# A change to a kernel

A Trainium2 kernel in raw Bass. Each change is traced through the code before it is run; then its result is given, and at the end why.

## The inputs

From the reference program:

~~~python
D_MODEL = 1024
BATCH = 1
SEQ = 512
DEPTH = 2
CHUNK = 64
N_META = 16
EPS = 1e-6
NEG_INF = -1e30
FFN_RESIDUAL = 0.5
D_FF = 2816
D_CONV = 512
CONV_WIDTH = 3
D_SSM = 512
SSM_GROUP = 16
SSM_GROUPS = D_SSM // SSM_GROUP
SSM_STATE = 64
DT_MIN = 0.001
DT_MAX = 0.1
D_IN_EVEN = 3 * D_CONV + D_SSM
D_MIX_EVEN = D_CONV + D_SSM
N_HEADS = 16
N_KV_HEADS = 4
Q_PER_KV = N_HEADS // N_KV_HEADS
HEAD_DIM = 64
D_QKV = (N_HEADS + 2 * N_KV_HEADS) * HEAD_DIM
WINDOW = 128
WINDOW_CHUNKS = WINDOW // CHUNK
N_EVEN = (DEPTH + 1) // 2
N_ODD = DEPTH // 2
kernel_name = 'hybrid_conv_s5_swa_macaron_trunk'
~~~

The reference program's inputs, by name, type and shape:

~~~text
x: float32 [1, 512, 1024]
meta_tokens: float32 [16, 1024]
norm_ff1: float32 [2, 1024]
ff1_w_gate: float32 [2, 1024, 2816]
ff1_w_up: float32 [2, 1024, 2816]
ff1_w_down: float32 [2, 2816, 1024]
norm_mix: float32 [2, 1024]
even_w_in: float32 [1, 1024, 2048]
conv_w: float32 [1, 3, 512]
ssm_lambda_re: float32 [1, 32, 64]
ssm_lambda_im: float32 [1, 32, 64]
ssm_log_step: float32 [1, 32]
ssm_b_re: float32 [1, 32, 64, 16]
ssm_b_im: float32 [1, 32, 64, 16]
ssm_c_re: float32 [1, 32, 16, 64]
ssm_c_im: float32 [1, 32, 16, 64]
ssm_d: float32 [1, 512]
glu_w: float32 [1, 512, 512]
glu_b: float32 [1, 512]
even_w_out: float32 [1, 1024, 1024]
attn_w_qkv: float32 [1, 1024, 1536]
attn_q_norm: float32 [1, 64]
attn_k_norm: float32 [1, 64]
attn_sinks: float32 [1, 16]
attn_w_o: float32 [1, 1024, 1024]
norm_ff2: float32 [2, 1024]
ff2_w_gate: float32 [2, 1024, 2816]
ff2_w_up: float32 [2, 1024, 2816]
ff2_w_down: float32 [2, 2816, 1024]
~~~

## The kernel

This version passes the check below. Parts that the changes do not touch are left out, as marked.

~~~python
import math
from contextlib import ExitStack
import concourse.bass as bass
from concourse import mybir
F32 = mybir.dt.float32
F32R = mybir.dt.float32r
I32 = mybir.dt.int32
ALU = mybir.AluOpType
ACT = mybir.ActivationFunctionType
AX_X = mybir.AxisListType.X
P = 128
ARENA = 11300
BLK = 16
UNITW = BLK * P
def trunk_program(nc, a, out, stop=None):
# ... lines 16 to 29 left out
    NT = SEQ // P
    NH = a["attn_sinks"].shape[1]
    HD = a["attn_q_norm"].shape[1]
    NKV = (a["attn_w_qkv"].shape[2] // HD - NH) // 2
    QP = NH // NKV
# ... lines 35 to 38 left out
    NB = NT * NKV
# ... lines 40 to 43 left out
    FF = [(0, 0)]
# ... lines 45 to 49 left out
    ATT = (FF[2][0] + FU, FF[2][1] + FJ)
    WO = (ATT[0] + 2 + NKV, ATT[1] + 2 * NKV)
    FF.append((WO[0] + KD // 2, WO[1] + KD))
# ... lines 53 to 62 left out
    with ExitStack() as ctx:
# ... lines 64 to 72 left out
        raw = sb("raw", [P, 2, UNITW])
# ... lines 74 to 132 left out
        (q_hat, k_all, va, vs, vm, bias, s_all, pn_m, p_w, p_m, stat, toks, keyn, rq, nq, sink_t, dist) = carve(
            [2 * 2 * SEQ, NKV * KROW, NT * 256, NT * 256, NKV * 2 * P, 2 * 2 * 2 * KEYS, 2 * 4 * KEYS, 2 * P, 512, P, 2 * 3 * 4, 6 * 8, 3 * 20, 2 * 16, 3 * 16, NH, P + META])
        q_hat = q_hat.rearrange("p (b c t n) -> p b c t n", b=2, c=NC, t=2)
        k_all = k_all.rearrange("p (g n) -> p g n", g=NKV)
        va = va.rearrange("p (j n) -> p j n", j=NT)
        vs = vs.rearrange("p (j n) -> p j n", j=NT)
        vm = vm.rearrange("p (g c n) -> p g c n", g=NKV, c=2)
# ... lines 140 to 147 left out
        w3h, w3l = act_h[:, NT * 2:NT * 3, 0:512], act_l[:, NT * 2:NT * 3, 0:512]
        raw_landed = [sem("raw_landed0"), sem("raw_landed1")]
        wh_ready, wl_ready = sem("wh_ready"), sem("wl_ready")
        tile_full, tile_evac = sem("tile_full"), sem("tile_evac")
# ... lines 152 to 208 left out
        def _(pool):
# ... lines 210 to 226 left out
            pool.wait_ge(raw_landed[0], 32)
# ... lines 228 to 256 left out
            def exp_of(o, x):
# ... lines 258 to 274 left out
                tt(S(K2), S(KF), S(K1), ALU.subtract)
# ... lines 276 to 310 left out
            tt(S(T2), S(T2), S(T1), ALU.subtract)
# ... lines 312 to 318 left out
            tt(S(CS), S(T0), S(T1), ALU.subtract)
# ... lines 320 to 337 left out
            tt(S(T1), S(T1), S(T2), ALU.subtract)
# ... lines 339 to 341 left out
            def cmul(o_r, o_i, x_r, x_i, y_r, y_i, t0, t1, t2, t3):
# ... lines 343 to 346 left out
                tt(o_r, t0, t1, ALU.subtract)
# ... lines 348 to 363 left out
            tt(v3(bb4), v3(bb4), tmp5, ALU.subtract)
# ... lines 365 to 369 left out
            for hf in range(KC // 2):
# ... lines 371 to 384 left out
                while k < NCH - 1:
# ... lines 386 to 392 left out
                    tt(cv[:, :, k + 1:k + 1 + n], ta, tb, ALU.subtract)
# ... lines 394 to 408 left out
            def table(ft, x_a, row_a, x_b, row_b, lo, n, at):
# ... lines 410 to 420 left out
                tt(buf, buf, ptmp[:, 0:w], ALU.subtract)
# ... lines 422 to 477 left out
            tt(d0[:, 0:P], d1, d0[:, 0:P], ALU.subtract)
# ... lines 479 to 518 left out
            for g_ in range(2, NKV):
# ... lines 520 to 524 left out
        def _(sp):
            def load_unit(c, i, sources):
                wait(sp, wl_ready, c - 1 + 2 * i)
                for src, b0, nk in sources:
                    m = src.shape[2]
                    sp.dma_start(raw[:, c % 2, b0 * P:b0 * P + nk * m].rearrange("p (k m) -> p k m", k=nk), src).then_inc(raw_landed[c % 2], 16)
# ... lines 531 to 572 left out
            kv = slice(NH * HD, (NH + 2 * NKV) * HD)
            for n in range(2):
                load_unit(ATT[0] + n, 0, [(w_qkv[:, 4 * n + 2 * m:4 * n + 2 * m + 2, kv], 2 * m * 4, 2) for m in range(2)])
            with sp.Fori(0, NKV // 2) as i:
# ... lines 577 to 579 left out
            with sp.Fori(0, KD // 4) as i:
                for s in range(2):
                    two_column_tiles(w_o, WO[0], s, i)
# ... lines 583 to 593 left out
        def _(pe):
# ... lines 595 to 612 left out
            def x_job(u, j, pair, slot, blocks, col, m=None, new_unit=True):
                if new_unit:
                    pe.wait_ge(wl_ready, u + 1)
                wait(pe, tile_evac, j - 1)
# ... lines 617 to 621 left out
            def output_tile(d):
                pe.wait_ge(tile_evac, FF[3][1] + FJ - KD + d + 1)
# ... lines 624 to 638 left out
            def ffn(n, col):
                m = FFNORM[n]
                u0, j0 = FF[n]
                done = 0
                for part, nf in enumerate(PART):
                    def gate_up(i, m=None):
                        for s in range(2):
                            u, j = u0 + s + 2 * i, j0 + 2 * s + 4 * i
                            if m == 0 and s == 0:
                                first_job(col)
                                first_scale()
                                pe.wait_ge(wl_ready, 1)
# ... lines 651 to 661 left out
                    j0 += 2 * nf
                    done += nf
                    def down(i):
                        for s in range(2):
                            pe.wait_ge(wl_ready, u0 + s + 2 * i + 1)
                            pe.wait_ge(tile_evac, j0 + s + 2 * i - 1)
# ... lines 668 to 680 left out
                    j0 += KD
# ... lines 682 to 713 left out
            def u_chunks(i):
                pe.wait_ge(tile_evac, MIX[1] + in_at["u", i] + 1)
# ... lines 716 to 768 left out
            for p in range(4 * KC):
                stages(2 * p)
                if p % 2 == 0:
                    pe.wait_ge(wl_ready, MIX[0] + p // 2 + 1)
                pe.wait_ge(tile_evac, MIX[1] + p - 1)
# ... lines 774 to 789 left out
            pe.wait_ge(wl_ready, GLU[0] + 1)
# ... lines 791 to 799 left out
            for j in range(2):
                pe.wait_ge(tile_evac, GLU[1] + j - 1)
# ... lines 802 to 805 left out
            for j in range(2, KC):
                pe.wait_ge(tile_evac, GLU[1] + j - 1)
                glu_blocks(j, 0, KC).then_inc(tile_full, 1)
            for d in range(KD):
                if d % 2 == 0:
                    pe.wait_ge(wl_ready, WOUT[0] + d // 2 + 1)
                pe.wait_ge(tile_evac, WOUT[1] + d - 1)
# ... lines 813 to 826 left out
            u0, j0 = ATT
            KVW = 2 * NKV * HD
# ... lines 829 to 844 left out
            pe.wait_ge(wl_ready, u0 + 1)
# ... lines 846 to 850 left out
            pe.wait_ge(wl_ready, u0 + 2)
            for tile_at in token_tiles:
                key_value(1, *tile_at).then_inc(kv_full, 1)
            def query_part(g, t, half, sums=None):
                slot = (u0 + g) % 2
                if half == 0:
                    if t == 0:
                        pe.wait_ge(wl_ready, u0 + 2 + g + 1)
                    if g:
                        pe.wait_ge(tile_evac, j0 + 2 * g + t - 1)
                        if t == 1:
                            pe.wait_ge(hn_var, g)
                c0, width, _ = REAL
                for k in range(half * KD // 2, (half + 1) * KD // 2):
                    b = t * KD + k
                    for q, (w, x) in enumerate(((wh, xh), (wh, xl), (wl, xh))):
                        last = nc.tensor.matmul(ps[:, 2 + t, :], w[:, slot, b * P:(b + 1) * P], x[:, k, c0:c0 + width],
                                                start=(k == 0 and q == 0), stop=(k == KD - 1 and q == 2))
                    if sums is not None:
                        at = 2 * (k - half * KD // 2)
                        query_sums(sums, at, at + 2)
                if half:
                    last.then_inc(tile_full, 1)
            def query_sums(g, c0=0, c1=NC):
                if c0 == 0:
                    pe.wait_ge(hn_sq, 2 * g + 2)
                    pe.wait_ge(tile_evac, j0 + 2 * g + 2)
                for c in range(c0, c1):
                    last = nc.tensor.matmul(ps[:, 3, 2 * c:2 * c + 2], q_squares[:, c * P:(c + 1) * P], pair_ones[:, 0:P:HD], start=True, stop=True)
                if c1 == NC:
                    last.then_inc(hn_sum, 1)
            def keys_t():
                pe.wait_ge(key_ready, NT + 1)
                for b in range(2):
                    nc.tensor.transpose(ps[:, 1, b * META:(b + 1) * META], r[0:META, b * P:(b + 1) * P], ident[0:META, 0:META])
                    for t in range(NT):
                        at = t % 2 * 256 + b * P
                        last = nc.tensor.transpose(ps[:, 6 + b, t * P:(t + 1) * P], (t_a, t_c)[t // 2][:, at:at + P], ident[:])
                    last.then_inc(kt_full, 1)
            def scores(n):
                g, j = divmod(n, NT)
                if j == 0:
                    pe.wait_ge(qn_step, QSTEPS * (g + 1))
                    pe.wait_ge(kt_act, g // 2 + 1)
                    pe.wait_ge(kt_dve, 1 + (g + 1) // 2)
                wait(pe, s_evac, n)
                for c in range(2):
                    at = (2 * j + c) * CH
                    for hh in range(2):
                        rows = slice(hh * HD, (hh + 1) * HD)
                        q_in = q_hat[rows, g % 2, 2 * j + c, :, :].rearrange("p t n -> p (t n)")
                        o = ps[:, 4 + hh, c * KEYS:(c + 1) * KEYS]
                        nc.tensor.matmul(o[:, 0:P], q_in, k_all[rows, g, at:at + P], start=True, stop=True)
                        last = nc.tensor.matmul(o[:, P:KEYS], q_in, k_all[rows, g, CH + SEQ:CH + SEQ + META + 1], start=True, stop=True)
                last.then_inc(s_full, 1)
            def probs_t(n):
                pe.wait_ge(pn_ready, n + 1)
                wait(pe, pw_evac, n)
                wait(pe, pm_evac, n)
                for k in range(4):
                    nc.tensor.transpose(ps[:, 6, k * P:(k + 1) * P], (t_a, t_c)[n % 2][:, k * P:(k + 1) * P], ident[:])
                nc.tensor.transpose(ps[:, 7, 0:P], pn_m[:, n % 2, :], ident[:]).then_inc(pt_full, 1)
            def values(n):
                g, j = divmod(n, NT)
                pe.wait_ge(pm_evac, n + 1)
                pe.wait_ge(pw_evac, n + 1)
                wait(pe, ol_done, n - 1)
                for c, x in enumerate((vs, va)):
                    o = ps[:, n % 2, c * P:(c + 1) * P]
                    nc.tensor.matmul(o, vm[:, g, c, :], p_m, start=True, stop=False)
                    for hh in range(2):
                        last = nc.tensor.matmul(o[hh * HD:(hh + 1) * HD], x[:, j, g * HD:(g + 1) * HD], p_w[:, (2 * c + hh) * P:(2 * c + hh + 1) * P], start=False, stop=True)
                last.then_inc(o_full, 1)
            for t in range(2):
                for half in range(2):
                    query_part(0, t, half)
            keys_t()
            query_sums(0)
            query_part(1, 0, 0)
            query_part(1, 0, 1)
            scores(0)
            query_part(1, 1, 0)
            scores(1)
            query_part(1, 1, 1)
            def out_part(d, k0, k1, sums=None):
                c0, width, _ = REAL
# ... lines 937 to 943 stand in the diff
                        pe.wait_ge(s_evac, NB)
                pe.wait_ge(ol_done, NT * ((k1 + 1) // 2))
                for k in range(k0, k1):
                    b = d % 2 * KD + k
                    for q, (w, x) in enumerate(((wh, act_h), (wh, act_l), (wl, act_h))):
                        last = nc.tensor.matmul(ps[:, 2 + d, :], w[:, (WO[0] + d // 2) % 2, b * P:(b + 1) * P], x[:, k, c0:c0 + width],
                                                start=(k == 0 and q == 0), stop=(k == KD - 1 and q == 2))
                    if sums is not None:
                        query_sums(sums, NT * (k - k0), NT * (k - k0 + 1))
                return last
            fill = {8: [(0, 0, 2)], 9: [(0, 2, 4)], 10: [(1, 0, 1)], 11: [(1, 1, 2)], 12: [(1, 2, 4)], 13: [(0, 4, 6)], 14: [(2, 0, 4)], 15: [(1, 4, 6), (2, 4, 6)]}
            for n in range(NB):
                g, j = divmod(n, NT)
                probs_t(n)
                if n + 2 < NB:
                    scores(n + 2)
                sums = g + 1 if j == 0 and g + 1 < NKV else None
                if g + 2 < NKV:
                    query_part(g + 2, j // 2, j % 2, sums)
                for d, k0, k1 in fill.get(n, ()):
                    out_part(d, k0, k1, sums)
                values(n)
            out_part(3, 0, 6)
            for d in range(4):
                out_part(d, KD - 2, KD).then_inc(tile_full, 1)
            for d in range(4, KD):
                c0, width, _ = REAL
                if d % 2 == 0:
                    pe.wait_ge(wl_ready, WO[0] + d // 2 + 1)
                if d >= 6:
                    pe.wait_ge(tile_evac, WO[1] + d - 5)
                for k in range(KD):
                    b = d % 2 * KD + k
                    block = lambda w, w3: w3[:, b // 4, b % 4 * P:(b % 4 + 1) * P] if d < 6 else w[:, (WO[0] + d // 2) % 2, b * P:(b + 1) * P]
                    for q, (w, x) in enumerate(((block(wh, w3h), act_h), (block(wh, w3h), act_l), (block(wl, w3l), act_h))):
                        last = nc.tensor.matmul(ps[:, d - 4, :], w, x[:, k, c0:c0 + width], start=(k == 0 and q == 0), stop=(k == KD - 1 and q == 2))
                last.then_inc(tile_full, 1)
            ffn(3, REAL)
        @block.scalar
        def _(act):
            def split_high(c, i, jobs):
                act.wait_ge(raw_landed[c % 2], 32 * (c // 2 + 1) + 32 * i)
                wait(act, tile_full, jobs)
                nc.scalar.activation(wh[:, c % 2, :], raw[:, c % 2, :], ACT.Copy).then_inc(wh_ready, 1)
            def norm_input(m, d, col, evacuated):
                cols = span(col)
                act.wait_ge(*evacuated)
                nc.scalar.activation(sq[:, cols], h[:, d, cols], ACT.Square).then_inc(sq_done, 1)
                scaled_high(m, d, col)
            def scaled_high(m, d, col):
                cols = span(col)
                nc.scalar.activation(xh[:, d, cols], h[:, d, cols], ACT.Copy,
                                     scale=vec[:, GAIN[m] + d:GAIN[m] + d + 1] if isinstance(d, int) else vec[:, bass.ds(d + GAIN[m], 1)]).then_inc(xh_done, 1)
            def root_mean(m, col):
                cols = span(col)
                act.wait_ge(var_ready, scaled(m))
                nc.scalar.activation(sq[:, cols], sq[:, cols], ACT.Sqrt).then_inc(sd_ready, 1)
            def output_tile(d):
                act.wait_ge(fin_full, d + 1)
                nc.scalar.activation(arena[:, d * SEQ:(d + 1) * SEQ], ps[:, 4 + d % 4, :], ACT.Copy).then_inc(fin_evac, 1)
            def ffn(n, col):
                m = FFNORM[n]
                u0, j0 = FF[n]
                cols = span(col)
                done = 0
                for part, nf in enumerate(PART):
                    def gate_up(i, first=False):
                        for s in range(2):
                            j, k = j0 + 2 * s + 4 * i, done + s + 2 * i
                            split_high(u0 + s + 1, i, j)
                            if first and s == 0 and n:
                                root_mean(m, col)
                            act.wait_ge(tile_evac, j + 1)
                            nc.scalar.activation(t_b[:, cols], t_a[:, cols], ACT.Silu).then_inc(silu_done[n], 1)
                            act.wait_ge(gated[n], k + 1)
                            nc.scalar.activation(act_h[:, s + 2 * i, cols], t_c[:, cols], ACT.Copy).then_inc(act_h_done[n], 1)
                    gate_up(0, part == 0)
                    with act.Fori(1, nf // 2) as i:
                        gate_up(i)
                    u0 += nf
                    j0 += 2 * nf
                    done += nf
                    def down(i, last=False):
                        for s in range(2):
                            if not (last and s == 1):
                                split_high(u0 + s + 1, i, j0 + s + 2 * i)
                            if part == 1 and n == 3 and 2 * i + s:
                                output_tile(2 * i + s - 1)
                            if part == 1 and n < 3:
                                norm_input(m + 1, s + 2 * i, col, (tile_evac, j0 + s + 2 * i + 1))
# ... lines 1034 to 1041 left out
                    j0 += KD
# ... lines 1043 to 1058 left out
            act.wait_ge(raw_landed[0], 32)
            GW = KD * P
            nc.scalar.activation(wh[:, 0, 0:GW], raw[:, 0, 0:GW], ACT.Copy).then_inc(gate_split[0], 1)
# ... lines 1062 to 1065 left out
            for d in range(KD):
                scaled_high(0, d, ALL)
                if d == KD // 2:
                    nc.scalar.activation(wh[:, 0, GW:2 * GW], raw[:, 0, GW:2 * GW], ACT.Copy).then_inc(wh_ready, 1)
            act.wait_ge(tok_r, 2)
            for t in range(NT):
                nc.scalar.activation(t_c[:, t * P:(t + 1) * P], ident[:], ACT.Copy, scale=tok[:, 1, t:t + 1]).then_inc(r_diag, 1)
            nc.scalar.activation(t_b[0:META, 0:META], ident[0:META, 0:META], ACT.Copy, scale=tok[0:META, 1, NT:NT + 1]).then_inc(r_diag, 1)
# ... lines 1074 to 1078 left out
            def chunks_evac(i):
                act.wait_ge(yf, YN[f"u{i}"])
                nc.scalar.activation(uc4[0:NCH].rearrange("c g (t h) -> c t g h", t=T),
                                     Y[0:NCH, :].rearrange("c (t g h) -> c t g h", t=T, g=GT), ACT.Copy).then_inc(ye, 1)
            def tables_evac(i):
                act.wait_ge(xf, XN[f"l{i}"])
                nc.scalar.activation(blt, X, ACT.Copy).then_inc(xe, 1)
# ... lines 1086 to 1089 left out
            def y_high(i):
                act.wait_ge(yf, YN[f"y{i}"])
                nc.scalar.activation(act_h[:, 2 * KC + i, :].rearrange("p (c b t) -> p b t c", b=2, t=4),
                                     ps[:, 6:8, 0:4 * NCH].rearrange("p b (t c) -> p b t c", t=4), ACT.Copy).then_inc(yth_done, 1)
            def conv_high(i):
                act.wait_ge(dve_mix, 5 * i + 5)
                nc.scalar.activation(act_h[:, i, :], t_a[:], ACT.Copy).then_inc(yah_done, 1)
# ... lines 1097 to 1120 left out
            conv_high(2)
            split_mix(8)
            gelu(3)
            y_high(3)
            conv_high(3)
            split_high(WOUT[0], 0, GLU[1])
            for k in range(KC):
                act.wait_ge(tile_full, GLU[1] + k + 1)
                nc.scalar.activation(halves(t_b, ALL), banks(2 * (k % 2), ALL), ACT.Sigmoid,
                                     bias=vec[:, V_GLUB + k:V_GLUB + k + 1]).then_inc(tile_evac, 1)
                act.wait_ge(yb_prod, k + 1)
                nc.scalar.activation(act_h[:, KC + k, :], t_a[:], ACT.Copy).then_inc(ybh_done, 1)
            def project(u0, j0, col, m):
                with act.Fori(0, KD // 4) as i:
                    for s in range(2):
                        split_high(u0 + s + 1, i, j0 + 2 * s + 4 * i)
                        for n in range(2):
                            norm_input(m, 2 * s + n + 4 * i, col, (tile_evac, j0 + 2 * s + n + 4 * i + 1))
            project(*WOUT, ALL, 2)
            ffn(1, ALL)
            ffn(2, ALL)
            u0, j0 = ATT
            split_high(u0 + 1, 0, j0)
            act.wait_ge(kv_half, 1)
            split_high(u0 + 2, 0, 0)
            KW = NKV * HD
            for n, (bank, width) in enumerate(((4, META), (5, P), (6, P), (7, P), (0, P))):
                act.wait_ge(kv_full, n + 1)
                wait(act, key_sum, n - 1)
                nc.scalar.activation(t_b[0:width, n % 2 * KW:(n % 2 + 1) * KW], ps[0:width, bank, 0:KW], ACT.Square).then_inc(key_sq, 1)
                if n == 0:
                    act.wait_ge(tok_ready, 1)
                    for c in range(4):
                        rows = slice(c * 32, c * 32 + META)
                        last = nc.scalar.activation(vm[rows, :, c // 2, c % 2 * HD:(c % 2 + 1) * HD], ps[0:META, bank, KW:2 * KW].rearrange("p (g n) -> p g n", g=NKV),
                                                    ACT.Copy, scale=toks[0:META, 0, 0:1])
                else:
                    for out_v, rows in windows(None, n - 1):
                        last = nc.scalar.activation(out_v, ps[rows, bank, KW:2 * KW], ACT.Copy, scale=toks[rows, 0, n:n + 1])
                last.then_inc(value_evac, 1)
            split_high(u0 + 3, 0, 0)
            def query_tile(g, t):
                act.wait_ge(tile_full, j0 + 2 * g + t + 1)
                wait(act, hn_sum, g)
                if g == 0:
                    act.wait_ge(key_ready, NT + 1)
                by_chunk = lambda x: x.rearrange("p (c n) -> p c n", c=NC)
                nc.scalar.activation(q_squares.rearrange("p (c t n) -> p c t n", c=NC, t=2)[:, :, t, :], by_chunk(ps[:, 2 + t, :]), ACT.Square).then_inc(hn_sq, 1)
                if g >= 2:
                    act.wait_ge(s_full, NT * (g - 1))
                nc.scalar.activation(q_hat[:, g % 2, :, t, :], by_chunk(ps[:, 2 + t, :]), ACT.Copy, scale=vec[:, V_QN:V_QN + 1]).then_inc(tile_evac, 1)
            def key_tile(g):
                act.wait_ge(kt_full, g // 2 + 1)
                for half in range(2):
                    last = nc.scalar.activation(k_all[half * HD:(half + 1) * HD, g, CH:CH + SEQ], ps[0:HD, 6 + g // 2, :], ACT.Copy, scale=vec[0:HD, V_KN:V_KN + 1])
                last.then_inc(kt_act, 1)
            def exps(n):
                st = stat[:, n % 2]
                act.wait_ge(nm_ready, n + 1)
                for k in range(4):
                    p = s_all[:, n % 2, k, 0:KEYS]
                    last = nc.scalar.activation(p, p, ACT.Exp, bias=st[:, 0, k:k + 1], accum_out=st[:, 1, k:k + 1])
                last.then_inc(es_ready, 1)
            def probs(n):
                act.wait_ge(pt_full, n + 1)
                nc.scalar.activation(p_w, ps[:, 6, :], ACT.Copy).then_inc(pw_evac, 1)
            def out_high(n):
                g, j = divmod(n, NT)
                act.wait_ge(o_full, n + 1)
                nc.scalar.activation(act_h[:, 2 * g:2 * g + 2, META + j * P:META + (j + 1) * P].rearrange("p t (c n) -> p t c n", c=2),
                                     ps[:, n % 2, 0:2 * P].rearrange("p (c t n) -> p t c n", c=2, t=2), ACT.Copy).then_inc(oh_done, 1)
            for t in range(2):
                query_tile(0, t)
            key_tile(0)
            split_high(u0 + 4, 0, j0 + 2)
            key_tile(2)
            query_tile(1, 0)
            exps(0)
            query_tile(1, 1)
            exps(1)
# ... lines 1201 to 1217 stand in the diff
                norm_input(5, d, REAL, (tile_evac, WO[1] + d + 1))
            ffn(3, REAL)
            act.wait_ge(fin_full, KD)
            last = (KD - 1) * SEQ
            nc.scalar.activation(arena[:, last + SEQ // 2:last + SEQ], ps[:, 4, SEQ // 2:SEQ], ACT.Copy).then_inc(fin_half[1], 1)
        @block.vector
        def _(dve):
            v = nc.vector
            def split_low(c, i):
                dve.wait_ge(wh_ready, c + 2 * i + 1)
                v.tensor_tensor(wl[:, c % 2, :], raw[:, c % 2, :], wh[:, c % 2, :].bitcast(F32), ALU.subtract).then_inc(wl_ready, 1)
            def tile(pair, col):
                return banks(2 * pair, col)
            def clear_sums(m):
                v.memset(ssq[:], 0.0).then_inc(ssq_step, 1)
            def norm_input(m, d, col):
                cols = span(col)
                dve.wait_ge(sq_done, KD * (m - 1) + d + 1)
                dve.wait_ge(ssq_step, (KD + 1) * (m - 1) + d + 1)
                v.tensor_tensor(ssq[:, cols], ssq[:, cols], sq[:, cols], ALU.add).then_inc(ssq_step, 1)
                scaled_low(m, d, col)
            def scaled_low(m, d, col):
                cols = span(col)
                dve.wait_ge(xh_done, KD * m + d + 1)
                gain = vec[:, GAIN[m] + d:GAIN[m] + d + 1] if isinstance(d, int) else vec[:, bass.ds(d + GAIN[m], 1)]
                v.scalar_tensor_tensor(xl[:, d, cols], h[:, d, cols], gain, xh[:, d, cols].bitcast(F32), ALU.mult, ALU.subtract).then_inc(x_ready, 1)
            def rms(m, col):
                cols = span(col)
                dve.wait_ge(ssum_full, m + 1)
                v.tensor_scalar(halves(sq, col), banks(4, col), 1.0 / DM, EPS, ALU.mult, ALU.add).then_inc(var_ready, 1)
                dve.wait_ge(sd_ready, scaled(m))
                v.reciprocal(r[:, cols], sq[:, cols]).then_inc(r_ready, 1)
                dve.wait_ge(r_ready, scaled(m))
            def residual(d, j, pair, scale, m, col):
                dve.wait_ge(tile_full, j + 1)
                hd = halves(h[:, d, :], col)
                v.scalar_tensor_tensor(hd, tile(pair, col), scale, hd, ALU.mult, ALU.add).then_inc(tile_evac, 1)
                if m is not None:
                    norm_input(m, d, col)
            def ffn(n, col):
                m = FFNORM[n]
                u0, j0 = FF[n]
                cols = span(col)
                done = 0
                for part, nf in enumerate(PART):
                    def gate_up(i, first=False):
                        for s in range(2):
                            j, k = j0 + 2 * s + 4 * i, done + s + 2 * i
                            split_low(u0 + s + 1, i)
                            if first and s == 0:
                                rms(m, col) if n else first_scale()
                            dve.wait_ge(tile_full, j + 1)
                            v.tensor_tensor(halves(t_a, col), tile(0, col), halves(r, col), ALU.mult).then_inc(tile_evac, 1)
                            dve.wait_ge(tile_full, j + 2)
                            wait(dve, act_ready[n], k)
                            v.tensor_tensor(halves(t_c, col), tile(1, col), halves(r, col), ALU.mult).then_inc(tile_evac, 1)
                            dve.wait_ge(tile_evac, j + 2)
                            dve.wait_ge(silu_done[n], k + 1)
                            v.tensor_tensor(t_c[:, cols], t_c[:, cols], t_b[:, cols], ALU.mult).then_inc(gated[n], 1)
                            dve.wait_ge(act_h_done[n], k + 1)
                            v.tensor_tensor(act_l[:, s + 2 * i, cols], t_c[:, cols], act_h[:, s + 2 * i, cols].bitcast(F32), ALU.subtract).then_inc(act_ready[n], 1)
                        if first and n == 0:
                            ssm_parameters()
                    gate_up(0, part == 0)
                    with dve.Fori(1, nf // 2) as i:
                        gate_up(i)
                    u0 += nf
                    j0 += 2 * nf
                    done += nf
                    more = m + 1 if part == 1 and n < 3 else None
                    if more is not None:
                        clear_sums(more)
                    def down(i, last=False):
                        for s in range(2):
                            if not (last and s == 1):
                                split_low(u0 + s + 1, i)
                            residual(s + 2 * i, j0 + s + 2 * i, s, 0.5, more, col)
                    if part == 1 and n == 3:
                        with dve.Fori(0, KD // 2 - 1) as i:
                            down(i)
# ... lines 1298 to 1302 left out
                    j0 += KD
# ... lines 1304 to 1317 left out
            v.tensor_tensor(wl[:, 0, 0:GW], raw[:, 0, 0:GW], wh[:, 0, 0:GW].bitcast(F32), ALU.subtract).then_inc(gate_split[1], 1)
# ... lines 1319 to 1323 left out
            dve.wait_ge(wh_ready, 1)
            v.tensor_tensor(wl[:, 0, GW:2 * GW], raw[:, 0, GW:2 * GW], wh[:, 0, GW:2 * GW].bitcast(F32), ALU.subtract).then_inc(wl_ready, 1)
# ... lines 1326 to 1342 left out
            def states(i):
# ... lines 1344 to 1354 left out
                v.tensor_tensor(z_g[:, :, 1:NCH], later(sq[:]), later(zs), ALU.subtract).then_inc(z_step, 1)
# ... lines 1356 to 1363 left out
            def y_low(i):
                dve.wait_ge(yth_done, i + 1)
                by_time = lambda x: x.rearrange("p (c b t) -> p b t c", b=2, t=4)
                v.tensor_tensor(by_time(act_l[:, 2 * KC + i, :]), ps[:, 6:8, 0:4 * NCH].rearrange("p b (t c) -> p b t c", t=4),
                                by_time(act_h[:, 2 * KC + i, :]).bitcast(F32), ALU.subtract).then_inc(ye, 1)
            def split_mix(k):
                split_low(MIX[0] + k, 0)
            def evac(p):
# ... lines 1372 to 1376 left out
                v.tensor_tensor(halves(dst, ALL), tile(p % 2, ALL), halves(r, ALL), ALU.mult).then_inc(tile_evac, 1)
            def conv(i):
                dve.wait_ge(tile_evac, MIX[1] + in_at["xa", i] + 1)
# ... lines 1380 to 1384 left out
            def conv_gate(i):
                dve.wait_ge(tile_evac, MIX[1] + in_at["b", i] + 1)
                v.tensor_tensor(t_a[:], t_a[:], t_c[:], ALU.mult).then_inc(dve_mix, 1)
            def conv_low(i):
                dve.wait_ge(yah_done, i + 1)
                v.tensor_tensor(act_l[:, i, :], t_a[:], act_h[:, i, :].bitcast(F32), ALU.subtract).then_inc(ya_ready, 1)
# ... lines 1391 to 1454 left out
            for k in range(KC):
# ... lines 1456 to 1458 left out
                dve.wait_ge(tile_evac, GLU[1] + k + 1)
                v.tensor_tensor(t_a[:], t_b[:], t_c[:], ALU.mult).then_inc(yb_prod, 1)
                dve.wait_ge(ybh_done, k + 1)
                v.tensor_tensor(act_l[:, KC + k, :], t_a[:], act_h[:, KC + k, :].bitcast(F32), ALU.subtract).then_inc(yb_ready, 1)
            def project(u0, j0, col, m):
                clear_sums(m)
                with dve.Fori(0, KD // 4) as i:
                    for s in range(2):
                        split_low(u0 + s + 1, i)
                        for n in range(2):
                            residual(2 * s + n + 4 * i, j0 + 2 * s + n + 4 * i, n, 1.0, m, col)
# ... lines 1470 to 1472 left out
            u0, j0 = ATT
# ... lines 1474 to 1504 left out
            def key_sums(n):
                dve.wait_ge(key_sq, n + 1)
                width = P if n else META
                v.tensor_reduce(ssk[0:width, NKV * n:NKV * (n + 1)], t_b[0:width, n % 2 * 256:(n % 2 + 1) * 256].rearrange("p (g n) -> p g n", g=NKV),
                                AX_X, ALU.add).then_inc(key_sum, 1)
            def key_norms(n0, n1):
                dve.wait_ge(key_sum, n1)
                by_tile = lambda x: x[:, NKV * n0:NKV * n1].rearrange("p (t g) -> p t g", g=NKV)
                of_tok = lambda x: x[:, n0:n1].unsqueeze(2).to_broadcast([P, n1 - n0, NKV])
                key(v.tensor_tensor(by_tile(ssk), by_tile(ssk), of_tok(r2_tok), ALU.mult))
                flat = lambda x: x[:, NKV * n0:NKV * n1]
# ... lines 1516 to 1518 left out
                for n in range(n0, n1):
                    dve.wait_ge(value_evac, n + 1)
                    width = P if n else META
                    bank = (4, 5, 6, 7, 0)[n]
                    dst = (t_a, t_c)[(n - 1) // 2][:, (n - 1) % 2 * 256:((n - 1) % 2 + 1) * 256] if n else r[0:META, 0:256]
                    by_head = lambda x: x.rearrange("p (g n) -> p g n", g=NKV)
                    v.tensor_tensor(by_head(dst), by_head(ps[0:width, bank, 0:256]),
                                    ky[0:width, NKV * n:NKV * (n + 1)].unsqueeze(2).to_broadcast([width, NKV, HD]), ALU.mult).then_inc(key_ready, 1)
            def key_tile(g):
                for half in range(2):
                    last = v.tensor_scalar(k_all[half * HD:(half + 1) * HD, g, CH:CH + SEQ], ps[HD:P, 6 + g // 2, :], vec[HD:P, V_KN:V_KN + 1], None, ALU.mult)
                last.then_inc(kt_dve, 1)
            def query_var(g):
                dve.wait_ge(hn_sum, g + 1)
                if g >= 2:
                    dve.wait_ge(qn_step, QSTEPS * (g - 1))
                by_chunk = lambda x: x.rearrange("p (c h) -> p c h", h=2)
                v.tensor_tensor(by_chunk(nq[:, g % 2, :]), by_chunk(ps[:, 3, 0:2 * NC]), r2_chunk[:, 0:NC].unsqueeze(2).to_broadcast([P, NC, 2]), ALU.mult).then_inc(hn_var, 1)
            def softmax(n):
                g, j = divmod(n, NT)
                st = stat[:, n % 2]
                if j == 0 and g >= 2:
                    dve.wait_ge(prep, count[f'bias{g}'])
                dve.wait_ge(s_full, n + 1)
                for c in range(2):
                    for hh in range(2):
                        col = 2 * (2 * j + c) + hh
                        last = v.scalar_tensor_tensor(s_all[:, n % 2, 2 * c + hh, 0:KEYS], ps[:, 4 + hh, c * KEYS:(c + 1) * KEYS], rq[:, g % 2, col:col + 1],
                                                      bias[:, g % 2, 1 if j == 0 and c == 0 else 0, hh, :], ALU.mult, ALU.add)
                last.then_inc(s_evac, 1)
                dve.wait_ge(s_evac, n + 1)
                v.tensor_reduce(st[:, 0, 0:4], s_all[:, n % 2, :, 0:KEYS], AX_X, ALU.max, negate=True).then_inc(nm_ready, 1)
            def normed(n):
                st = stat[:, n % 2]
                dve.wait_ge(es_ready, n + 1)
                v.reciprocal(st[:, 2, 0:4], st[:, 1, 0:4]).then_inc(rd_ready, 1)
                dve.wait_ge(rd_ready, n + 1)
                wait(dve, pt_full, n - 1)
                p = s_all[:, n % 2, :, :]
                by_tile = lambda x: x.rearrange("p (k n) -> p k n", k=4)
                of_den = lambda w: st[:, 2, 0:4].unsqueeze(2).to_broadcast([P, 4, w])
                v.tensor_tensor(by_tile((t_a, t_c)[n % 2][:, 0:4 * P]), p[:, :, 0:P], of_den(P), ALU.mult)
                v.tensor_tensor(by_tile(pn_m[:, n % 2, :])[:, :, 0:META + 1], p[:, :, P:KEYS], of_den(META + 1), ALU.mult).then_inc(pn_ready, 1)
            def probs_meta(n):
                dve.wait_ge(pt_full, n + 1)
                v.tensor_copy(p_m, ps[:, 7, 0:P]).then_inc(pm_evac, 1)
            def out_low(n):
                g, j = divmod(n, NT)
                dve.wait_ge(oh_done, n + 1)
                cols = lambda x: x[:, 2 * g:2 * g + 2, META + j * P:META + (j + 1) * P].rearrange("p t (c n) -> p t c n", c=2)
                v.tensor_tensor(cols(act_l), ps[:, n % 2, 0:2 * P].rearrange("p (c t n) -> p t c n", c=2, t=2),
                                cols(act_h).bitcast(F32), ALU.subtract).then_inc(ol_done, 1)
            dve.wait_ge(prep, count["att_consts"])
            split_low(u0 + 1, 0)
            tstep(v.memset(keyn[:, 0, 0:NKV], 1.0))
            token_norms()
            split_low(u0 + 2, 0)
            for n in range(3):
                key_sums(n)
            key_norms(0, 3)
            for n in range(3, 5):
                key_sums(n)
            key_norms(3, 5)
            split_low(u0 + 3, 0)
            dve.wait_ge(kt_full, 2)
            for b in range(2):
                src = slice(b * HD, (b + 1) * HD)
                for half in range(2):
                    last = v.tensor_scalar(k_all[half * HD:(half + 1) * HD, b:NKV:2, CH + SEQ:CH + SEQ + META], ps[src, 1, 0:2 * META].rearrange("p (g n) -> p g n", g=2),
                                           vec[src, V_KN:V_KN + 1], None, ALU.mult)
            last.then_inc(kt_dve, 1)
            query_var(0)
            key_tile(1)
            softmax(0)
            split_low(u0 + 4, 0)
            key_tile(3)
            normed(0)
            softmax(1)
            for n in range(NB):
                g, j = divmod(n, NT)
# ... lines 1599 to 1615 stand in the diff
                    split_low(WO[0] + d // 2 + 1, 0)
                dve.wait_ge(tile_full, WO[1] + d + 1)
                hd = h[:, d, META:L]
                v.tensor_tensor(hd, ps[:, 2 + d if d < 4 else d - 4, :], hd, ALU.add).then_inc(tile_evac, 1)
                norm_input(5, d, REAL)
            ffn(3, REAL)
            dve.wait_ge(fin_full, KD)
            last = (KD - 1) * SEQ
            v.tensor_copy(arena[:, last:last + SEQ // 2], ps[:, 4 + (KD - 1) % 4, 0:SEQ // 2]).then_inc(fin_half[0], 1)
_INS = ['x', 'meta_tokens', 'norm_ff1', 'ff1_w_gate', 'ff1_w_up', 'ff1_w_down', 'norm_mix', 'even_w_in', 'conv_w',
        'ssm_lambda_re', 'ssm_lambda_im', 'ssm_log_step', 'ssm_b_re', 'ssm_b_im', 'ssm_c_re', 'ssm_c_im', 'ssm_d',
        'glu_w', 'glu_b', 'even_w_out', 'attn_w_qkv', 'attn_q_norm', 'attn_k_norm', 'attn_sinks', 'attn_w_o',
        'norm_ff2', 'ff2_w_gate', 'ff2_w_up', 'ff2_w_down']
def kernel(**inputs):
    import numpy as _np
    import concourse.bacc as _bacc
    from concourse import mybir as _mybir
    from concourse.bass_utils import run_bass_kernel_spmd as _run
    nc = _bacc.Bacc("TRN2", target_bir_lowering=False, num_devices=1)
    arrays, args = {}, {}
    for name in _INS:
        arr = _np.ascontiguousarray(inputs[name])
        arrays[f"in_{name}"] = arr
        args[name] = nc.dram_tensor(f"in_{name}", arr.shape, _mybir.dt.from_np(arr.dtype), kind="ExternalInput").ap()
    out = nc.dram_tensor("out", arrays["in_x"].shape, _mybir.dt.float32, kind="ExternalOutput").ap()
    trunk_program(nc, args, out)
    res = _run(nc, [arrays], core_ids=[0])
    return res.results[0]["out"]
~~~

## The check

Each version is built for the chip and then run in the instruction-level simulator with its race detector on. The run must end, and the outputs must be finite and agree with the reference within bounds. A version can fail by a data race, a semaphore race, a deadlock, NaN or inf, wrong values, a read of memory that it has not written, or a refusal by the build. The simulator fills memory that was never written with NaN and refuses most reads of bytes that still belong to an earlier tile. The race detector takes semaphore waits and drains, with what follows from them, as order. Queue order serves between TensorE's matmuls and transposes, except in the row-tile case below; on another engine it does not order a compute instruction's write after an earlier compute instruction's read, whatever the distance. It also counts as data races, when nothing orders them, two engines on one PSUM bank and 32-partition quadrant, reads included; two matmuls from different row tiles of one tiling mode into one bank and quadrant; and two Pool instructions in which different Q7 cores both read or both write the same 16 partitions, the cores being counted from each operand's start partition. A wait on an engine's compute instruction covers its earlier compute instructions. Most reads of SBUF or PSUM bytes last written under another tensor's name are refused, padding included.

## Change 1, to the kernel above

~~~diff
--- before.py
+++ after.py
@@ -937,7 +937,7 @@
                 if k0 == 0:
                     pe.wait_ge(wl_ready, WO[0] + d // 2 + 1)
                     if d < 2:
-                        pe.wait_ge(tile_evac, j0 + 2 * NKV)
+                        pe.wait_ge(tile_evac, j0 + 2 * NKV - 1 + d)
                         if d:
                             pe.wait_ge(hn_var, NKV)
                     else:
@@ -1201,17 +1201,16 @@
             for n in range(NB):
                 g = n // NT
                 probs(n)
+                if g + 2 < NKV and n % 2 == 1:
+                    query_tile(g + 2, n % NT // 2)
                 if n + 2 < NB:
                     exps(n + 2)
-                if g + 2 < NKV and n % 2 == 1:
-                    query_tile(g + 2, n % NT // 2)
                 out_high(n)
                 if n % NT == 0 and g + 2 <= NKV:
                     split_high(u0 + 4 + (g + 1) % 2, (g + 1) // 2, j0 + 2 * (g + 2))
-                if n == NB - NT:
-                    c = WO[0] + 2
-                    act.wait_ge(raw_landed[c % 2], 32 * (c // 2 + 1))
-                    nc.scalar.activation(w3h, raw[:, c % 2, :].rearrange("p (t n) -> p t n", t=NT), ACT.Copy).then_inc(wh_ready, 1)
+            c = WO[0] + 2
+            act.wait_ge(raw_landed[c % 2], 32 * (c // 2 + 1))
+            nc.scalar.activation(w3h, raw[:, c % 2, :].rearrange("p (t n) -> p t n", t=NT), ACT.Copy).then_inc(wh_ready, 1)
             for d in range(KD):
                 if d in (4, 6):
                     split_high(WO[0] + d // 2 + 1, 0, WO[1] + d)
@@ -1599,17 +1598,16 @@
                 probs_meta(n)
                 if n + 1 < NB:
                     normed(n + 1)
-                if j == 1 and g + 1 < NKV:
-                    query_var(g + 1)
                 if n + 2 < NB:
                     softmax(n + 2)
+                if j == 0 and g + 1 < NKV:
+                    query_var(g + 1)
                 out_low(n)
                 if j == 2 and g + 2 <= NKV:
                     split_low(u0 + 4 + (g + 1) % 2, (g + 1) // 2)
-                if n == NB - NT:
-                    c = WO[0] + 2
-                    dve.wait_ge(wh_ready, c + 1)
-                    v.tensor_tensor(w3l, raw[:, c % 2, :].rearrange("p (t n) -> p t n", t=NT), w3h.bitcast(F32), ALU.subtract).then_inc(wl_ready, 1)
+            c = WO[0] + 2
+            dve.wait_ge(wh_ready, c + 1)
+            v.tensor_tensor(w3l, raw[:, c % 2, :].rearrange("p (t n) -> p t n", t=NT), w3h.bitcast(F32), ALU.subtract).then_inc(wl_ready, 1)
             clear_sums(5)
             for d in range(KD):
                 if d in (4, 6):
~~~

### Trace

1. Hunks in order.
- PE `out_part`: for d < 2 the wait on `tile_evac` goes from j0+8 to j0+7+d. This gates the first write of bank 2 (d=0) or bank 3 (d=1).
- ACT loop: `query_tile(g+2, ...)` moves in front of `exps(n+2)`. It touches banks 2 and 3, `q_squares`, `q_hat`, `hn_sq`, `tile_evac`, and on the other side `s_all`, `stat`, `es_ready`.
- ACT: the `w3h` split (unit WO[0]+2, act_h blocks 8 to 11, `wh_ready`) moves from n=12 to after the loop.
- DVE loop: `query_var(g+1)` goes from j==1 before softmax to j==0 after softmax. It touches bank 3, `nq`, `hn_var`.
- DVE: the `w3l` split moves to after the loop (`wl_ready`).

2. Numbers: NT=4, NKV=4, NB=16, KD=8, WO = (u0+6, j0+8). In attention, `tile_evac` is incremented only by `query_tile`, so tile (g,t) brings it to j0+2g+t+1.

3. Is j0+7 enough for out_part(0,0,2) at n=8? It writes bank 2+d = 2. The last reader of bank 2 is query_tile(3,0), which reads `ps[:, 2 + t, :]` twice and increments on the second read, to j0+7. The Square before it is covered as an earlier ACT instruction. DVE reads no query tile in bank 2. Could a different increment supply the seventh? DVE residual increments need `tile_full` at WO[1]+1, far later. The count closes this.

4. The same call carries sums=3. After k=0, `query_sums(3,0,4)` writes bank 3. It waits `hn_sq` 8 and `tile_evac` j0+2*3+2 = j0+8, so query_tile(3,1) has left bank 3. The relaxed wait therefore does not reach bank 3. For d=1, at n=10, the wait is j0+8 plus `hn_var` 4, which covers query_var(3)'s read of bank 3.

5. Can ACT block in query_tile before exps(n+2)?
- n=1: query_tile(2,0) needs `tile_full` j0+5, `hn_sum` 2 and `s_full` 4. PE at n=1 issues probs_t(1) (`pn_ready` 2, from normed(1), needing exps(1), before the loop), scores(3) (`s_evac` 3, softmax(2), DVE n=0), then query_part(2,0,1), which increments `tile_full`. `hn_sum` 2 comes from PE n=0. None needs exps(3).
- n=3: query_tile(2,1) needs PE n=3. probs_t(3) needs normed(3), hence exps(3), which ACT issued at n=1. scores(5) needs softmax(4), at DVE n=2. PE's values(2) before it needs `pw_evac` 3 and `ol_done` 1; ACT n=2 and out_low(0) give these.
- n=7: query_tile(3,1) needs `tile_full` j0+8. scores(9) needs softmax(8), DVE n=6, which follows normed(7) (exps(7), ACT n=5). values(6) needs `ol_done` 5, out_low(4), after out_high(4). PE n=6 needs `qn_step` 3·QSTEPS, fed by query_var(2), now at n=4.
The general need at odd n is exps(n), already issued two trips earlier. No cycle.

6. Does the moved query_tile overwrite something still read? `q_squares` is guarded by `hn_sum` g; `q_hat[:, g%2]` by `s_full` NT*(g-1): 4 for g=2 (scores 0 to 3), 8 for g=3 (scores 4 to 7). Those waits travel with the call. exps touches only `s_all` and `stat`, which query_tile does not touch.

7. query_var on DVE.
- n=0: query_var(1) waits `hn_sum` 2. PE n=0 runs probs_t(0), scores(2), then query_part(2,0,0,sums=1). Its waits are `wl_ready` u0+5 (split_low(u0+4) before the loop), `tile_evac` j0+3 and j0+4, `hn_sq` 4, all from ACT before the loop. scores(2) needs softmax(1), also before. So `hn_sum` arrives without anything later in DVE n=0.
- n=4: query_var(2) waits `hn_sum` 3 and `qn_step` QSTEPS. PE n=4 needs `wl_ready` u0+6 (DVE n=2), `hn_sq` 6 and j0+6 (ACT n=3).
- n=8: query_var(3) waits `hn_sum` 4. PE n=8 needs `wl_ready` u0+7 (split_low with i=1 at DVE n=6, after ACT's split at n=4), `ol_done` 4, j0+7, j0+8, `hn_sq` 8 (ACT n=7). All precede it. No cycle either.

8. Does earlier query_var break bank 3 or `nq`? PE's next bank 3 write, query_part(g,1,0), waits `hn_var` g: 2 at n=2, 3 at n=6. These are now met sooner by the same instruction. `nq[:, g%2]` reuse is behind `qn_step` QSTEPS*(g-1), kept inside the function.

9. Pool writes `rq[:, g%2]` in left-out lines. If it relies on `hn_var` as cover for softmax's old reads, is that lost? query_var(2) runs at n=4, and softmax(3), last reader of slot 0, at n=1; query_var(3) at n=8, and softmax(7) at n=5. Both still precede. For `bias`, the same softmaxes are the last readers, so cover is the same. The pool lines themselves are not shown.

10. DVE queue order is not WAR protection: does softmax(n+2) still have order after normed(n) read `s_all[:, n%2]`? It waits `s_full` n+3; scores(n+2) follows probs_t(n), which waited `pn_ready` n+1. Unaffected by the move.

11. The w3 splits. `wh_ready` order: u0+5 at n=0, u0+6 at n=4, u0+7 at n=8, then u0+8 after the loop, before split_high(WO[0]+3) at d=4. DVE: n=2, 6, 10, then w3l waiting `wh_ready` c+1 = u0+9. Counts stay in step. Does PE need this unit inside its loop? fill stops at d=2; out_part(2,0,4) waits `wl_ready` WO[0]+2, met at DVE n=10. Only d=4 waits WO[0]+3, after values(15) and the four increments. ACT needs out_high(15), DVE out_low(15); neither waits for PE d=4.

12. Raw slot: the load of unit WO[0]+4 waits `wl_ready` WO[0]+3, i.e. after w3l, so raw is not overwritten under the late reads. SP just waits longer. act_h blocks 8 to 11 are not touched by out_high, which writes 2g, 2g+1 up to 7. split_high(WO[0]+3) waits `tile_full` WO[1]+4, given by PE's out_part increments without w3.

13. Banks after the loop: d=4 writes bank 0, behind `ol_done` 16 through out_part(d,6,8). Not changed.

14. Weighing: the riskiest new access is out_part(0)'s write to bank 2 while query_tile(3,1) may still read bank 3. It is closed by the j0+7 count and, for the sums, by `pe.wait_ge(tile_evac, j0 + 2 * g + 2)`. All moved waits are fed by earlier work. What remains is the unseen Pool code. Forecast: the version should pass.

Verdict before the run: it passes the check (chance of passing: 91 in 100).

### Result

The version passed the check. It also gave the right result on a Trainium2 chip.

## Why change 1 passed

A near version deadlocked:

~~~text
DeadlockException: Deadlock detected!
simulate(): machine quiescent with 18 timeline(s) still parked — deadlock:
  core 0 I-10024: parked on SemWait { wait: SyncWait { sync_type: semaphore, id: 101, ant_name: Some("raw_landed1"), wait_mode: sem_ge_imm, wait_value: Some(2176), wait_reg: None }, receive_overhead_ns: 8 }
  core 0 I-1055: parked on SemWait { wait: SyncWait { sync_type: semaphore, id: 187, ant_name: Some("s_evac"), wait_mode: sem_ge_imm, wait_value: Some(4), wait_reg: None }, receive_overhead_ns: 35 }
[cut]
~~~

From that version to this one:

~~~diff
--- before.py
+++ after.py
@@ -1209,7 +1209,7 @@
                 if n % NT == 0 and g + 2 <= NKV:
                     split_high(u0 + 4 + (g + 1) % 2, (g + 1) // 2, j0 + 2 * (g + 2))
-                c = WO[0] + 2
-                act.wait_ge(raw_landed[c % 2], 32 * (c // 2 + 1))
-                nc.scalar.activation(w3h, raw[:, c % 2, :].rearrange("p (t n) -> p t n", t=NT), ACT.Copy).then_inc(wh_ready, 1)
+            c = WO[0] + 2
+            act.wait_ge(raw_landed[c % 2], 32 * (c // 2 + 1))
+            nc.scalar.activation(w3h, raw[:, c % 2, :].rearrange("p (t n) -> p t n", t=NT), ACT.Copy).then_inc(wh_ready, 1)
             for d in range(KD):
                 if d in (4, 6):
@@ -1606,7 +1606,7 @@
                 if j == 2 and g + 2 <= NKV:
                     split_low(u0 + 4 + (g + 1) % 2, (g + 1) // 2)
-                c = WO[0] + 2
-                dve.wait_ge(wh_ready, c + 1)
-                v.tensor_tensor(w3l, raw[:, c % 2, :].rearrange("p (t n) -> p t n", t=NT), w3h.bitcast(F32), ALU.subtract).then_inc(wl_ready, 1)
+            c = WO[0] + 2
+            dve.wait_ge(wh_ready, c + 1)
+            v.tensor_tensor(w3l, raw[:, c % 2, :].rearrange("p (t n) -> p t n", t=NT), w3h.bitcast(F32), ALU.subtract).then_inc(wl_ready, 1)
             clear_sums(5)
             for d in range(KD):
~~~

The easiest place to break was the `w3h`/`w3l` split. The message's `raw_landed1` value 2176 is 32·68, and `32 * (c // 2 + 1)` with odd c gives c = 135, so `WO[0]` = 133 and `u0` = 127. Unit 135 is loaded only after `wait(sp, wl_ready, c - 1 + 2 * i)`, that is `wl_ready` 134, which needs unit 133 split by both engines. ACT splits unit 133 at n=4 and DVE at n=6.

The near version ran the unit 135 wait on every trip. At n=0 ACT stood on it with unit 133's split still behind it, while DVE stood on `dve.wait_ge(wh_ready, c + 1)`. That closes a cycle.

The `s_evac` 4 waiter is likely in left-out Pool code. softmax(3) would supply it at DVE n=1, which is never reached.

Here the split follows the loop. Units 133 and 134 are then already split (ACT n=4 and 8, DVE n=6 and 10), and no PE work inside the loop needs unit 135. In the earlier passing kernel `if n == NB - NT` placed it at n=12, also late enough. The deciding rule comes from the code: a queue may not wait for a load that depends on its own later work. The moved `query_tile`, `query_var` and the j0+7 wait keep their suppliers ahead of them.

The trace in hindsight. Step 11 decided it: it puts the splits in order and finds that only d=4 waits `WO[0]` + 3, after `values(15)`. Step 12 adds the `raw` slot guard, and steps 5 and 7 close the moved calls. Step 9 rested on left-out Pool code for `rq` and `bias`; the pass with the race detector settles that doubt in the simulator, and the chip run gave the right result. The trace did not ask how early the split could stand, which is where the near version fails: `wl_ready` 134 must come before unit 135 lands.

To carry over. When a split of a streamed unit moves into or out of a loop, check that each engine has already issued the splits of the earlier units that the unit's load waits for, and that no consumer inside the loop needs it sooner.
